# A change to a kernel

A Trainium2 kernel in raw Bass. Each change is traced through the code before it is run; then its result is given, and at the end why.

## The inputs

From the reference program:

~~~python
D_MODEL = 2048
BATCH = 1
SEQ = 256
DEPTH = 1
HEAD_DIM = 128
N_HEADS_A = 8
N_HEADS_B = 8
D_A = N_HEADS_A * HEAD_DIM
D_B = N_HEADS_B * HEAD_DIM
D_MIX = D_A + D_B
IDX_HEADS = 16
IDX_DIM = 64
DSA_TOPK_MAX = 256
MOBA_BLOCK = 256
MOBA_TOPK_MAX = 3
DSA_Q_CHUNK = 64
MOBA_Q_CHUNK = 16
RMS_EPS = 1e-6
NEG_INF = -1e30
COL_WIDTHS = [D_A, D_A, D_A, D_A,
              IDX_HEADS * IDX_DIM, IDX_DIM, IDX_HEADS,
              D_B, D_B, D_B, D_B]
D_IN = sum(COL_WIDTHS)
COL_SPLITS = [int(s) for s in np.cumsum(COL_WIDTHS)[:-1]]
D_MIX_2 = D_MODEL
RWKV_HEAD = 64
RWKV_WIDTH = D_MIX_2 // 2
RWKV_HEADS = RWKV_WIDTH // RWKV_HEAD
DECAY_LORA = 64
AAA_LORA = 64
GATE_LORA = 160
GN_EPS = 64e-5
QK_NOPE = 128
QK_ROPE = 64
V_HEAD = 128
MLA_WIDTH = D_MIX_2 - RWKV_WIDTH
MLA_HEADS = MLA_WIDTH // V_HEAD
Q_LORA = 512
KV_LORA = 512
ROPE_THETA = 10000.0
Q_BLOCK = 128
D_FF = 5632
CONV_W = 3
NORM_EPS = 1e-6
NEG_INF_2 = -1e30
D_IN_2 = sum(IN_SPLITS)
def setup_inputs(seed=0):
    out = dict(first_inputs(seed))
    for name, value in second_inputs(seed + 1).items():
        if name != "x":
            out[name + "_2"] = value
    return out
def setup_inputs(seed=0):
    import zlib
    import numpy as np
    out = dict(_drawn_inputs(seed))
    spreads = {}
    factors = {'b_ada': 5.589,
     'g_norm': 4.218,
     'q_norm_a': 8.0,
     'k_norm_a': 8.0,
     'k_norm_idx': 5.782,
     'q_norm_b': 8.0,
     'k_norm_b': 8.0,
     'rwkv_w2_2': 64.0,
     'rwkv_k_k_2': 27.481,
     'rwkv_gn_w_2': 16.184,
     'rwkv_gn_b_2': 45.61,
     'mla_q_norm_g_2': 8.0,
     'mla_kv_norm_g_2': 5.574,
     'ffn_conv_b_2': 27.61,
     'rwkv_k_a_2': 5.085,
     'rwkv_r_k_2': 3.729,
     'ffn_norm_g_2': 7.636}
    for name, (base, spread) in spreads.items():
        noise = np.random.default_rng([zlib.crc32(name.encode()), seed]).standard_normal(out[name].shape)
        drawn = base * np.exp(spread * noise) if base else spread * noise
        out[name] = jnp.asarray(drawn.astype(out[name].dtype))
    for name, factor in factors.items():
        out[name] = (out[name] * factor).astype(out[name].dtype)
    return out
~~~

## The kernel

This version passes the check below. Parts that the changes do not touch are left out, as marked.

~~~python
from contextlib import ExitStack
import numpy as np
import concourse.bass as bass
from concourse import mybir
F32 = mybir.dt.float32
F32R = mybir.dt.float32r
I32 = mybir.dt.int32
ALU = mybir.AluOpType
ACT = mybir.ActivationFunctionType
AX_X = mybir.AxisListType.X
ds = bass.ds
P = 128
L = 256
TT = L // P
D = 2048
KT = D // P
DH = 128
HEADS = 8
D_A = HEADS * DH
# ... lines 20 to 26 left out
SPAN = P + L
NSLOT = 4
PK = 4
PIECES = KT // PK
CH = 512
# ... lines 32 to 42 left out
MLA_W = HEADS * (DH + ROPE)
# ... lines 44 to 83 left out
class Steps:
    def __init__(self, sem, names):
        self.sem, self.names, self.at = sem, names, 0
    def mark(self, ins, name):
        assert self.names[self.at % len(self.names)] == name, (self.names[self.at % len(self.names)], name)
        self.at += 1
        ins.then_inc(self.sem, 1)
    def wait(self, eng, name, step):
        eng.wait_ge(self.sem, step * len(self.names) + (self.names.index(name) + 1))
def build(nc, a, out):
    ctx = ExitStack()
    with ctx:
        def sb(name, *shape, dt=F32):
            return ctx.enter_context(nc.sbuf_tensor(name, [P, *shape], dt))
        def sem(name):
            return ctx.enter_context(nc.semaphore(name))
        BANK = [ctx.enter_context(nc.psum_tensor(f"bank{i}", [P, 512], F32)) for i in range(8)]
        base = (nc.sbuf_base + 31) // 32 * 32
        ctx.enter_context(nc.sbuf_tensor("slab", [P, 52944], F32))
        def sb(name, off, *shape, dt=F32):
            return nc.alloc_sbuf_tensor_at(name, [P, *shape], dt, offset=base + 4 * off)
        X = sb("X", 0, TT, D)
        WR = sb("WR", 4096, NSLOT, PK * CH)
        WL = sb("WL", 4096, NSLOT, PK * CH, dt=F32R)
# ... lines 108 to 114 stand in the diff
        level0T = sb("level0T", 25216, P)[:]
        small = sb("small", 25344, 512)
        masks = sb("masks", 25856, 1216)
        causal_dist = masks[:, 0:SPAN]
        causal_mask = masks[:, SPAN:2 * SPAN]
        bias_a = masks[:, 2 * SPAN:3 * SPAN]
        slope = sb("slope", 27072, 2 * HEADS)
        ARENA = 25600
        arena = sb("arena", 27088, ARENA)
        diag = sb("diag", 52688, TT, P)
        used = [0]
        def at(off, *shape):
            n = int(np.prod(shape))
            assert off + n <= ARENA, (off, n)
            v = arena[:, off:off + n]
            used[0] = off + n
            if len(shape) == 1:
                return v
            names = "abcd"[:len(shape)]
            return v.rearrange(f"p ({' '.join(names)}) -> p {' '.join(names)}",
                               **{m: s for m, s in zip(names[1:], shape[1:])})
        def col(name, j=0, n=1):
            g, row, _ = VEC[name]
# ... lines 138 to 156 left out
        Z1 = at(4096, 2, TT, D_A)
        QT = at(8192, 2, HEADS, L)
        KTT = at(12288, 2, HEADS, L)
        XN = [at(o, D) for o in (5120, 19968)]
        rows = at(16384, 4, P)
        stage = at(16896, 2, TT, CH)
        square = at(18944, TT, CH)
        QI = at(19968, 8, L)
        S_sb = at(16896, 2, SPAN)
        Pr = at(17664, 2, SPAN)
        PTs = at(18432, 2, SPAN)
        KI = at(22016, TT, KW)
        KIT = at(23200, L)
        KIX = at(22176, TT, 2, P)
        KB = at(22688, 2, L)
        relu = at(23200, 2, CH)
        score = at(24224, SPAN)
        work = at(24608, SPAN)
        kin_g = at(24992, IDX_DIM)
        mod_row = at(4096, CH)
        CA = at(4608, KT, 32)
        ada_w = [at(8192 + PK * CH * i, PK * CH) for i in range(4)]
        gate_sum = at(19200, CH)
# ... lines 180 to 190 stand in the diff
        SH = at(8196, 4, L)
        S2, Pr2, PT2 = at(7168, 2, SPAN), at(7936, 2, SPAN), at(8704, 2, SPAN)
        CQ = at(9472, 4, LORA)
        YM = at(9472, TT, 1024)
        KPE = at(11520, TT, ROPE)
        CT = at(11648, 8, L)
        QN = at(13696, HEADS, L)
        KN = at(15744, HEADS, L)
        VM = at(17792, TT, 1024)
        QPE = at(19840, TT, 512)
        QPR = at(20864, TT, 512)
        QPT = at(21888, 4, L)
        KPX = at(22912, TT, 2, P)
        KPT = at(23424, 2, L)
        ang = at(23936, 2, TT, 32)
        turns = at(24064, 2, TT, 32)
        inv_freq = at(24192, 32)
        rope_tmp = at(24224, 4, 256)
        pos_i = arena[:, 25248:25250].bitcast(I32)
        pos = at(25250, 2)
        XN2 = at(13696, TT, D)
        hf2 = at(17792, 2, 2, L)
        hf3 = at(20864, 2, 2, L)
        cstat = small[:, 256:260]
        crstd = small[:, 260:264]
        half1 = sb("half1", 11264, 5120)
        RA = sb("RA", 16384, 2, 8, L)
        Lw = YR
        El, KKn = RA[:, 0], RA[:, 1]
        Bv = sb("Bv", 22528, 8, L)
# ... lines 221 to 261 left out
        AH = sb("AH", 27088 + 22576, 2, PK, L, dt=F32R)
        AL = sb("AL", 27088 + 13872, 2, PK, L, dt=F32R)
# ... lines 264 to 278 left out
        xT_ready, xT_taken = sem("xT_ready"), sem("xT_taken")
# ... lines 280 to 286 left out
        probsT_ready, probsT_taken, out_ready, out_taken = map(
            sem, ["probsT_ready", "probsT_taken", "out_ready", "out_taken"])
# ... lines 289 to 291 left out
        hi_ready, lo_ready, ht_ready, a_ready, c_wide = map(
            sem, ["hi_ready", "lo_ready", "ht_ready", "a_ready", "c_wide"])
# ... lines 294 to 318 left out
        def attention_pe(pe, heads, base, qk, v, Pr, PTs, beside=lambda h: None):
# ... lines 320 to 330 left out
            for h in range(heads):
# ... lines 332 to 334 left out
                for n, c0 in enumerate((0, P, 2 * P)):
                    last = pe.transpose(BANK[2 + h % 2][:, n * P:(n + 1) * P], Pr[:, h % 2, c0:c0 + P], ident[:])
# ... lines 337 to 341 left out
                if h >= 2:
                    pe.wait_ge(out_taken, 2 * (base + h - 1))
# ... lines 344 to 349 left out
        def attention_act(act, heads, base, S_sb, Pr, PTs, beside=lambda h: None):
            def exps(h):
# ... lines 352 to 354 left out
                for t, (c0, w) in enumerate(((0, P), (P, L))):
                    act.activation(Pr[:, h % 2, c0:c0 + w], S_sb[:, h % 2, c0:c0 + w], ACT.Exp,
                                   bias=nmax[:, 2 * h + t:2 * h + t + 1],
                                   accum_out=rowsum[:, 2 * h + t:2 * h + t + 1]).then_inc(probs_ready, 1)
            def turn(h):
# ... lines 360 to 362 left out
                act.activation(PTs[:, h % 2, :], BANK[2 + h % 2][:, 0:SPAN], ACT.Copy).then_inc(probsT_taken, 1)
# ... lines 364 to 370 left out
        def attention_dve(dve, own, heads, base, bias, coef, emit, S_sb, beside=lambda h: None):
            def maxima(h):
# ... lines 373 to 375 left out
                dve.scalar_tensor_tensor(out=S_sb[:, h % 2, :], in0=bias(h), scalar=coef(h),
# ... lines 377 to 379 left out
                for t, (c0, w) in enumerate(((0, P), (P, L))):
                    dve.tensor_reduce(nmax[:, 2 * h + t:2 * h + t + 1], S_sb[:, h % 2, c0:c0 + w], AX_X, ALU.max,
                                      negate=True).then_inc(max_ready, 1)
            def finish(h):
# ... lines 384 to 386 left out
                for t in range(TT):
                    emit(h, t, BANK[6 + h % 2][:, t * DH:(t + 1) * DH],
                         rsum_inv[:, 2 * h + t:2 * h + t + 1]).then_inc(out_taken, 1)
# ... lines 390 to 404 left out
        n_wo = n_gate + KT
        n_wag = n_wo + 4 * PIECES
# ... lines 407 to 416 left out
        def whole(n):
            return n_gate <= n < n_wo or n_low <= n < n_wo2
# ... lines 419 to 445 left out
        def low_part(eng, n, s, more, ready):
            w = (s, width_of(n), tiles_of(n))
            eng.wait_ge(hi_ready, more * 2 + (2 * nth(n) + s + 1))
            eng.tensor_tensor(half(WL, n % NSLOT, *w), half(WR, n % NSLOT, *w), half(WH, nth(n) % 2, *w),
                              ALU.subtract).then_inc(ready, 1)
# ... lines 451 to 471 left out
        def _(sp):
# ... lines 473 to 533 left out
            for k in range(KT):
                ada_row(n_gate + k, k, 2 * D)
            with sp.Fori(0, 4) as i:
                chunk(n_wo, w_out, i * CH, CH, shift=i * PIECES)
# ... lines 538 to 568 left out
            for s in range(2):
                for t in range(TT):
                    sp.wait_ge(fin_ready, TT * s + t + 1)
                    o = slice(s * D // 2, (s + 1) * D // 2)
# ... lines 573 to 575 left out
        def _(pool):
# ... lines 577 to 579 left out
            own.link(pool.memset(ident[:], 0.0))
            pool.affine_select(out=ident[:], in_=ident[:], compare_op=ALU.not_equal, fill=1.0, base=0,
# ... lines 582 to 591 left out
            for h in range(2 * HEADS):
                pool.memset(slope[:, h:h + 1], float(np.float32(2.0 ** (-8.0 * (h % HEADS + 1) / HEADS)))) \
# ... lines 594 to 604 left out
            lows(n_wo, n_wag)
# ... lines 606 to 689 left out
            for g in range(4):
                k = slice(8 + 2 * g, 10 + 2 * g)
                pool.wait_ge(y_hi, g + 1)
                pool.tensor_tensor(HL[:, k, :], YMT[:, 2 * g:2 * g + 2, :], HH[:, k, :], ALU.subtract).then_inc(ht_ready, 1)
# ... lines 694 to 699 left out
        CONSTS = 1 + 4 + 2 * HEADS + 1
        @block.tensor
        def _(pe):
# ... lines 703 to 719 left out
            def tok_chunk(n, pair, width, more=0, begin=lambda kk: None, rot=0):
                for q in range(PIECES):
                    wh, wl = view(WH, nth(n + q) % 2, width), view(WL, (n + q) % NSLOT, width)
                    for k in range(PK):
                        kk = q * PK + k
                        begin(kk)
                        split(n + q, k, more)
                        for t in range(TT):
                            o = slice(t * P, (t + 1) * P)
                            last = product(BANK[2 * pair + t][:, 0:width], (HH[:, (kk + rot) % KT, o], HL[:, (kk + rot) % KT, o]),
                                           (wh[:, k, :], wl[:, k, :]), kk == 0, kk == KT - 1)
                        done(k, last)
            def feat_chunk(n, pair, width, more=0, begin=lambda kk: None, pk=PK):
                for q in range(KT // pk):
                    wh, wl = view(WH, nth(n + q) % 2, width, pk), view(WL, (n + q) % NSLOT, width, pk)
                    for k in range(pk):
                        kk = q * pk + k
                        begin(kk)
                        split(n + q, k, more, pk)
                        for f in range(width // P):
                            o = slice(f * P, (f + 1) * P)
                            last = product(BANK[2 * pair + f // 2][:, (f % 2) * L:(f % 2 + 1) * L],
                                           (wh[:, k, o], wl[:, k, o]), (HH[:, kk, :], HL[:, kk, :]),
                                           kk == 0 and f % 2 == 0, kk == KT - 1)
                        done(k, last, pk)
            def wide_chunk(n, first, width, more=0, begin=lambda kk: None):
                for q in range(PIECES):
                    wh, wl = view(WH, nth(n + q) % 2, width), view(WL, (n + q) % NSLOT, width)
                    for k in range(PK):
                        kk = q * PK + k
                        begin(kk)
                        split(n + q, k, more)
                        for f in range(width // P):
                            o = slice(f * P, (f + 1) * P)
# ... lines 754 to 756 left out
                            last = pe.matmul(bank[:, 0:L], wl[:, k, o], HX[:, 0, kk, :], start=False, stop=kk == KT - 1,
                                             skip_group_check=True)
                        done(k, last)
            def ada_piece(n, k, bank):
                arrived(n)
                for g in range(4):
                    o = slice(32 * g, 32 * g + 32)
                    last = pe.matmul(bank[o, :], CW[:, k, :], WR[:, n % NSLOT, g * CH:(g + 1) * CH], start=k == 0,
                                     stop=k == KT - 1)
                last.then_inc(piece_done, 1)
            def mod_piece(n):
# ... lines 768 to 771 left out
                for g in range(4):
                    o = slice(32 * g, 32 * g + 32)
# ... lines 774 to 782 left out
            def piece(n, q, token, first, width):
                wh, wl = view(WH, nth(n) % 2, width), view(WL, n % NSLOT, width)
                for k in range(PK):
                    kk = q * PK + k
                    if kk % 2 == 0:
                        pe.wait_ge(ht_ready, kk // 2 + 1)
                    split(n, k)
                    if token:
                        for t in range(TT):
                            o = slice(t * P, (t + 1) * P)
                            last = product(BANK[first + t][:, 0:width], (HH[:, kk, o], HL[:, kk, o]),
                                           (wh[:, k, :], wl[:, k, :]), kk == 0, kk == KT - 1)
                    else:
                        for f in range(width // P):
                            o = slice(f * P, (f + 1) * P)
                            last = product(BANK[first + f // 2][:, (f % 2) * L:(f % 2 + 1) * L],
                                           (wh[:, k, o], wl[:, k, o]), (HH[:, kk, :], HL[:, kk, :]),
                                           kk == 0 and f % 2 == 0, kk == KT - 1)
                    done(k, last)
            def to_feature(src, g, first, base, scaled=False):
                bank = BANK[first + (base + g) % 2]
                if base + g >= 2:
                    pe.wait_ge(xT_taken, 2 * (base + g - 1))
                for f in range(2):
                    for t in range(TT):
                        o = bank[:, f * L + t * P:f * L + (t + 1) * P]
                        x = src[:, t, (2 * g + f) * P:(2 * g + f + 1) * P]
                        last = (pe.matmul(o, x, diag[:, t, :], start=True, stop=True) if scaled else
                                pe.transpose(o, x, ident[:]))
                last.then_inc(xT_ready, 1)
            def all_to_feature(src, kt, first, base):
                for g in range(kt // 2):
                    to_feature(src, g, first, base)
            def taken(ht, *turn):
                def begin(kk):
                    if kk % 2 == 0:
                        if turn and kk // 2 + 2 < 8:
                            turn[0](kk // 2 + 2)
                        pe.wait_ge(ht_ready, ht + kk // 2 + 1)
                return begin
            pe.wait_ge(consts_set, 1)
            pe.wait_ge(c_in, 16)
            pe.transpose(BANK[7][:, 0:KT], c_rows[0:KT, :], ident[0:KT, 0:KT]).then_inc(cT_ready, 1)
# ... lines 826 to 829 left out
            for g, r in enumerate(GROUP_ROWS):
                last = pe.transpose(BANK[6][:, g * P:g * P + r], rows[0:r, g, :], ident[0:r, 0:r])
            last.then_inc(colsT_ready, 1)
            pe.wait_ge(xn_ready, 2)
            for g in range(8):
                to_feature(X, g, 4, 0, scaled=True)
            for n in range(4, 8):
                mod_piece(n)
            for q in range(4):
                more = 8 * (q + 1)
                mod_cols(q)
                for i, (token, first, width) in enumerate(((False, 1, P), (False, 4, CH), (False, 6, CH), (True, 2, CH))):
# ... lines 842 to 845 left out
                    if q == 3 and i == 1:
                        pe.wait_ge(kiT_taken, 1)
                        for t in range(TT):
                            last = pe.transpose(BANK[0][:, t * P:t * P + P], KIT[:, t * P:(t + 1) * P], ident[:])
# ... lines 850 to 852 left out
            for lo in range(2):
                for t in range(TT):
                    last = pe.transpose(BANK[4][:, lo * L + t * P:lo * L + (t + 1) * P], KIX[:, t, lo, :], ident[:])
# ... lines 856 to 865 left out
            def index_from(s):
                def begin(kk):
                    if kk % 2 == 1:
                        index_step(s + kk // 2)
                return begin
            for b in range(2):
                for j in range(8):
                    if b == 0 and j == 0:
                        continue
                    if b == 0 and j == 1:
                        pe.wait_ge(kb_ready, 1)
                    pe.wait_ge(act_took, b * 16 + 6 + 2 * j - 2)
                    tok_chunk(n_br + PIECES * j, (j + 1) % 2, CH, more=b * (8 * PIECES),
                              **(dict(begin=index_from(8 * (j - 5))) if b == 0 and j in (5, 6) else {}))
                    if 1 <= j <= 4:
                        c = j - 1
                        pe.wait_ge(head_normed, b * 4 + c + 1)
                        for g in range(2):
                            for f in range(2):
                                for t in range(TT):
                                    h = 2 * g + f
                                    last = pe.transpose(BANK[4 + 2 * (c % 2) + g][:, f * L + t * P:f * L + (t + 1) * P],
                                                        stage[:, c % 2, t, h * P:(h + 1) * P], ident[:])
# ... lines 889 to 918 stand in the diff
            pe.wait_ge(xn_ready, 4)
            turn_x = lambda g: to_feature(X, g, 4, 16, scaled=True)
            turn_x(0)
            turn_x(1)
            wide_chunk(n_wag, 0, 3 * P, begin=taken(16, turn_x))
            for j in range(3):
                if j == 1:
                    pe.wait_ge(xT_taken, 2 * 24)
                elif j == 2:
                    pe.wait_ge(act_took, ACT_RKV + 2)
                tok_chunk(n_c + PIECES * j, 2 + (1 + j) % 2, C_WIDTH[j])
            def rkv_chunk(i, j):
                if not isinstance(i, int):
                    pe.wait_ge(raw_taken, i * 8 + (4 * j - 1))
                elif j == 0:
                    pe.wait_ge(raw_taken, 3)
                else:
                    pe.wait_ge(act_took, ACT_RKV + 6)
                wide_chunk(n_rkv + PIECES * j, 4 * j, CH, more=i * (2 * PIECES))
            for j in range(2):
                rkv_chunk(0, j)
            with pe.Fori(1, 3) as i:
                for j in range(2):
# ... lines 942 to 947 left out
            for g in range(4):
                for f in range(2):
                    for q in range(2):
                        rows_ = slice(64 * q, 64 * q + 64)
# ... lines 952 to 964 left out
            pe.wait_ge(xT_taken, 2 * 29)
# ... lines 966 to 996 left out
            pe.wait_ge(xT_taken, 2 * 31)
# ... lines 998 to 1029 left out
            attention_pe(pe, HEADS, 2 * HEADS,
# ... lines 1031 to 1035 left out
            pe.wait_ge(out_taken, 6 * HEADS)
            all_to_feature(YM, 8, 4, 31)
            pe.wait_ge(xT_taken, 2 * 35)
# ... lines 1039 to 1041 left out
            halves = (slice(0, N), slice(N, P))
# ... lines 1043 to 1139 left out
            def y_spread():
                pe.wait_ge(y_rstd_sq, 1)
                pe.wait_ge(sel_set, 1)
                for g in range(4):
                    o = slice(32 * g, 32 * g + 32)
                    pe.matmul(BANK[g][:, :], head_sel[o, :], y_scale[o, :], start=True, stop=True).then_inc(y_sum, 1)
            def out2_piece(m, begin=lambda kk: None):
# ... lines 1147 to 1149 left out
                for k in range(PK):
                    kk = q * PK + k
                    begin(kk)
                    split(n, k)
                    for t in range(TT):
                        o = slice(t * P, (t + 1) * P)
                        last = product(BANK[(4 + 2 * c) % 8 + t][:, :], (HH[:, kk, o], HL[:, kk, o]),
                                       (wh[:, k, :], wl[:, k, :]), kk == KT // 2, kk == KT // 2 - 1)
                    done(k, last)
            def attended(kk):
                if kk % 2 == 0:
                    pe.wait_ge(ht_ready, 24 + (kk - 8) // 2 + 1)
# ... lines 1162 to 1178 left out
            turn_x = lambda g: to_feature(X, g, 4, 35, scaled=True)
# ... lines 1180 to 1186 left out
            gate_up(0, begin=taken(28, turn_x))
            with pe.Fori(1, FF // CH) as i:
                gate_up(i)
            def down(g, first, final, more=0):
                pe.wait_ge(a_ready, more + (g + 1))
                for c in range(4):
# ... lines 1193 to 1196 left out
                    for k in range(PK):
                        split(n, k, more * PIECES)
                        for t in range(TT):
                            o = slice(t * P, (t + 1) * P)
# ... lines 1201 to 1210 left out
        def _(act):
            own = Chain(act, act_chain_s)
            act.dma_start(c_rows[0:KT, :], a["c"][0].rearrange("(a n) -> a n", n=P)).then_inc(c_in, 16)
            for t in range(TT):
                act.dma_start(X[:, t, :], a["x"][0, t * P:(t + 1) * P, :]).then_inc(x_in, 16)
            def high(n, more=0, first=lambda s: None):
                for s in range(2):
                    first(s)
                    if s == 0:
                        act.wait_ge(piece_in[n % NSLOT], more * (16 // NSLOT) + 16 * (n // NSLOT + 1))
                    if nth(n) >= 2 or not isinstance(more, int):
                        if s == 0:
                            act.wait_ge(half_done, more + (nth(n) - 1))
                        else:
                            act.wait_ge(piece_done, more + (SPLIT[nth(n) - 2] + 1))
                    w = (s, width_of(n), tiles_of(n))
                    act.activation(half(WH, nth(n) % 2, *w), half(WR, n % NSLOT, *w), ACT.Copy).then_inc(hi_ready, 1)
            def rest_then_next(n, more=0, following=True, rest=True):
                for q in (2, 3, 4, 5)[0 if rest else 2:4 if following else 2]:
                    high(n + q, more)
            def sqrt_of(dst, src):
                return act.activation(dst, src, ACT.Sqrt)
            def read_chunk(n, pair, dsts, func=ACT.Copy, more=0, width=CH, parts=P):
# ... lines 1234 to 1237 left out
            act.activation(cs, BANK[7][:, 0:KT], ACT.Silu).then_inc(cs_ready, 1)
# ... lines 1239 to 1243 left out
            for g in range(8):
                act.wait_ge(xT_ready, g + 1)
                act.activation(xT[:, 2 * g:2 * g + 2, :].rearrange("p f n -> p (f n)"), BANK[4 + g % 2][:, :],
                               ACT.Copy).then_inc(xT_taken, 2)
            def take_feature(dsts, base, gains=None):
                for g in range(len(dsts) // 2):
                    act.wait_ge(xT_ready, base + g + 1)
                    for f in range(2):
                        k = 2 * g + f
                        act.activation(dsts[k], BANK[4 + (base + g) % 2][:, f * L:(f + 1) * L], ACT.Copy,
                                       scale=gains[k] if gains else 1.0).then_inc(xT_taken, 1)
            def take_split(hf, groups, base, ht, n, gains=None, biases=None):
                for g in range(groups):
                    if g == 6:
                        high(n + 2)
                    act.wait_ge(xT_ready, base + g + 1)
                    if g >= 2:
                        act.wait_ge(ht_ready, ht + g - 1)
                    for f in range(2):
                        k = 2 * g + f
                        src = BANK[4 + (base + g) % 2][:, f * L:(f + 1) * L]
                        if biases:
                            ins = act.activation(hf[:, g % 2, f, :], src, ACT.Identity, bias=biases[k], scale=gains[k])
                        else:
                            ins = act.activation(hf[:, g % 2, f, :], src, ACT.Copy, scale=gains[k] if gains else 1.0)
                        ins.then_inc(xT_taken, 1)
                high(n + 3)
            for q in range(4):
                act.wait_ge(ada_done, 8 * (q + 1))
                act.activation(mod_row, BANK[0][:, :], ACT.Copy).then_inc(row_took, 1)
                high(n_in + 4 * q)
# ... lines 1275 to 1278 left out
                high(n_in + 4 * q + 1)
                if q == 3:
                    act.wait_ge(piece_done, n_in + 13)
                    act.activation(KIT, BANK[1][:, 0:L], ACT.Copy).then_inc(kiT_taken, 1)
                high(n_in + 4 * q + 2)
                high(n_in + 4 * q + 3)
            act.wait_ge(ki_ready, 1)
            for t in range(TT):
                act.activation(KI[:, t, :], BANK[0][:, t * P:t * P + KW], ACT.Copy).then_inc(act_took, 1)
            def take_queries(j):
                act.wait_ge(piece_done, n_in + 14 + j)
                for t in range(TT):
                    act.activation(QI[:, 4 * j + 2 * t:4 * j + 2 * t + 2, :].rearrange("p a n -> p (a n)"),
                                   BANK[4 + 2 * j + t][:, :], ACT.Copy).then_inc(act_took, 1)
            take_queries(0)
            high(n_br + PIECES)
# ... lines 1295 to 1297 left out
            high(n_br + PIECES + 1)
            act.wait_ge(kixT_ready, 1)
            act.activation(KB.rearrange("p a n -> p (a n)"), BANK[4][:, :], ACT.Copy).then_inc(kb_ready, 1)
# ... lines 1301 to 1307 left out
            for b in range(2):
                more = b * (8 * PIECES)
                for j in range(8):
                    n, pair = n_br + PIECES * j, (j + 1) % 2
                    scoring = b == 0 and j in (5, 6)
                    relus = lambda p: dict(first=lambda s: index_relu(8 * (j - 5) + 2 * p + s)) if scoring else {}
                    if b or j:
                        high(n + 2, more, **relus(0))
                        high(n + 3, more, **relus(1))
                    if 1 <= j <= 4:
                        act.wait_ge(head_var, b * 4 + j)
                        hr = hrstd[:, 8 * ((j - 1) % 2):8 * ((j - 1) % 2) + 8]
                        sqrt_of(hr, hr).then_inc(head_rstd, 1)
                    if (b == 0 or j < 7) and b + j:
                        high(n + 4, more, **relus(2))
                        high(n + 5, more, **relus(3))
                    if j < 4:
                        if j >= 2:
                            act.wait_ge(headT_ready, b * 4 + (j - 1))
                        read_chunk(n, pair, [stage[:, j % 2, t, :] for t in range(TT)], more=more)
                    elif j < 6:
                        read_chunk(n, pair, [V1[:, ds(b, 1), t, (j - 4) * CH:(j - 3) * CH].rearrange("p o n -> p (o n)")
                                             for t in range(TT)], more=more)
                    else:
                        read_chunk(n, pair, [Z1[:, ds(b, 1), t, (j - 6) * CH:(j - 5) * CH].rearrange("p o n -> p (o n)")
                                             for t in range(TT)], func=ACT.Silu, more=more)
                    if 1 <= j <= 4:
                        c = j - 1
                        act.wait_ge(headT_ready, b * 4 + c + 1)
                        dst = QT if c < 2 else KTT
                        for g in range(2):
                            h = 4 * (c % 2) + 2 * g
                            act.activation(dst[:, ds(b, 1), h:h + 2, :].rearrange("p o a n -> p (o a n)"),
                                           BANK[4 + 2 * (c % 2) + g][:, :], ACT.Copy,
# ... lines 1342 to 1355 stand in the diff
                    act.activation(junk[:, t, c * CH:(c + 1) * CH], X[:, t, c * CH:(c + 1) * CH], ACT.Square,
                                   accum_out=sq4[:, 4 * t + c:4 * t + c + 1]).then_inc(ssq_ready, 1)
            def norm_act(q):
                act.wait_ge(var_ready, q + 1)
                sqrt_of(rstd, rstd).then_inc(rstd_ready, 1)
            for c in range(4):
                rest_then_next(n_wo + PIECES * c, rest=c > 0)
                if c >= 1:
                    squares(c - 1, XN2, 0)
            squares(3, XN2, 0)
            for t in range(TT):
                act.dma_start(pos_i[:, t:t + 1], a["positions_2"][0, t * P:(t + 1) * P].rearrange("(p o) -> p o", o=1)) \
                   .then_inc(pos_in, 16)
            norm_act(1)
            take_split(hf2, 8, 16, 16, n_wag, [col("attn_norm_g_2", k) for k in range(KT)])
            act.wait_ge(ang_ready, 1)
            act.activation(ang.rearrange("p s t n -> p (s t n)"), turns.rearrange("p s t n -> p (s t n)"),
                           ACT.Sin).then_inc(trig_ready, 1)
            rest_then_next(n_wag, rest=False)
            for j in range(3):
                rest_then_next(n_c + PIECES * j)
                act.wait_ge(piece_done, n_c + PIECES * (j + 1))
                for t in range(TT):
                    for (b0, b1), which, (c0, c1) in C_PARTS[j]:
                        dst = KPE[:, t, :] if which == 2 else CQ[:, 2 * which + t, c0:c1]
                        ins = act.activation(dst, BANK[4 + 2 * ((1 + j) % 2) + t][:, b0:b1], ACT.Copy)
# ... lines 1382 to 1411 left out
            for part in range(4):
                dst, o = (QN, KN)[part // 2], 4 * (part % 2)
                act.wait_ge(lora_ready, part + 1)
                for t in range(TT):
                    act.activation(dst[:, o + 2 * t:o + 2 * t + 2, :].rearrange("p a n -> p (a n)"), BANK[t][:, :],
                                   ACT.Copy, scale=scale if part < 2 else 1.0).then_inc(act_took, 1)
                act.wait_ge(piece_done, n_uq + 2 * (part + 1))
                for t in range(TT):
                    if part < 2:
                        act.activation(QPE[:, t, part * 256:(part + 1) * 256], BANK[2 + t][:, 0:256], ACT.Copy,
                                       scale=scale).then_inc(act_took, 1)
                    else:
                        act.activation(VM[:, t, (part - 2) * CH:(part - 1) * CH], BANK[2 + t][:, :],
                                       ACT.Copy).then_inc(act_took, 1)
# ... lines 1426 to 1441 left out
            def gate_out(g):
# ... lines 1443 to 1448 left out
                act.activation(G[:, 2 * g:2 * g + 2, :].rearrange("p f n -> p (f n)"), BANK[g % 2][:, :],
                               ACT.Copy).then_inc(g_copied, 1)
            attention_act(act, HEADS, 2 * HEADS, S2, Pr2, PT2, lambda h: gate_out(h - 6) if h >= 6 else None)
            gate_out(2)
            gate_out(3)
            for g in range(4):
                act.wait_ge(xT_ready, 31 + g + 1)
                act.activation(YMT[:, 2 * g:2 * g + 2, :].rearrange("p f n -> p (f n)"), BANK[4 + (31 + g) % 2][:, :],
                               ACT.Copy).then_inc(xT_taken, 2)
            P_, A_ = Steps(pe_step, pe_names), Steps(act_step, act_names)
            S_, AS_ = Steps(pe_state, pe_state_names), Steps(act_state, act_state_names)
            def take(name, s, c, bank, c0, dst):
                P_.wait(act, f"{name}_{s}", c)
                A_.mark(act.activation(dst, BANK[4 * s + bank][:, c0:c0 + dst.shape[1]], ACT.Copy), f"{name}_{s}")
            def take_state(m, c):
                for s in range(2):
# ... lines 1465 to 1467 left out
                    AS_.mark(act.activation(dst, heads4(BANK[4 * s + 2][:, c0:c0 + 4 * N]), ACT.Copy), f"{name}_{s}")
# ... lines 1469 to 1486 left out
            for g in range(4):
                act.activation(HH[:, 8 + 2 * g:10 + 2 * g, :], YMT[:, 2 * g:2 * g + 2, :], ACT.Copy).then_inc(y_hi, 1)
            high(n_wo2)
# ... lines 1490 to 1492 left out
            high(n_wo2 + 1)
            act.wait_ge(y_var, 1)
            sqrt_of(y_scale, y_scale).then_inc(y_rstd_sq, 1)
            high(n_wo2 + 2)
            for g in range(4):
# ... lines 1498 to 1501 left out
                if g >= 1:
                    high(n_wo2 + 2 + g)
            for m in range(6, 4 * PIECES + 2):
                if m - 2 in WO2_END[:3]:
                    squares(WO2_END.index(m - 2), XN3, 8)
                high(n_wo2 + m)
# ... lines 1508 to 1510 left out
            take_split(hf4, 8, 35, 28, n_gu, [col("ffn_norm_g_2", k) for k in range(KT)])
# ... lines 1512 to 1528 left out
        def _(dve):
# ... lines 1530 to 1540 left out
            def make_diag(q):
                dve.wait_ge(rstd_ready, q + 1)
                for t in range(TT):
                    dve.tensor_scalar(diag[:, t, :], ident[:], rstd[:, t:t + 1], None, ALU.mult).then_inc(xn_ready, 1)
            def ht_split(hf, groups, base, first):
                for g in range(groups):
                    k = slice(first + 2 * g, first + 2 * g + 2)
                    dve.wait_ge(xT_taken, 2 * (base + g + 1))
                    own.link(dve.tensor_copy(HH[:, k, :], hf[:, g % 2]))
                    dve.tensor_tensor(HL[:, k, :], hf[:, g % 2], HH[:, k, :], ALU.subtract).then_inc(ht_ready, 1)
            def spread_c(dst):
                dve.tensor_copy(dst, cs.unsqueeze(2).to_broadcast([P, KT, 32])).then_inc(c_wide, 1)
# ... lines 1553 to 1567 left out
            for q in range(4):
                o = slice(4 * q, 4 * q + 4)
                dve.wait_ge(mod_cols_ready, q + 1)
                own.link(dve.tensor_tensor(two_rows(mod[:, 0:2 * KT])[:, :, o],
                                           BANK[0][:, 0:8].rearrange("p (j h) -> p h j", h=2),
                                           two_rows(col("b_ada", 0, 2 * KT))[:, :, o], ALU.add))
                dve.scalar_tensor_tensor(out=gs[:, o], in0=mod[:, KT + 4 * q:KT + 4 * q + 4], scalar=1.0,
                                         in1=col("g_norm", 4 * q, 4), op0=ALU.add, op1=ALU.mult).then_inc(mod_ready, 1)
                for g in (2 * q, 2 * q + 1):
                    k = slice(2 * g, 2 * g + 2)
                    dve.wait_ge(x_scaled, 2 * (g + 1))
                    own.link(dve.tensor_copy(HH[:, k, :], xT[:, k, :]))
                    dve.tensor_tensor(HL[:, k, :], xT[:, k, :], HH[:, k, :], ALU.subtract).then_inc(ht_ready, 1)
# ... lines 1581 to 1632 left out
                    own.link(dve.tensor_tensor(gt, gt, eq, ALU.add))
                    own.link(dve.tensor_scalar(gt, gt, -1.0, -NEG, ALU.add, ALU.mult))
                    own.link(dve.tensor_tensor(gt, gt, causal_dist[:, c0:c0 + w], ALU.add))
            for b in range(2):
                for j in range(4):
                    s = stage[:, j % 2]
                    flat = s.rearrange("p t n -> p (t n)")
                    sq = square.rearrange("p t n -> p (t n)")
                    dve.wait_ge(act_took, b * 16 + 6 + 2 * (j + 1))
                    own.link(dve.tensor_tensor(sq, flat, flat, ALU.mult))
                    hs, hr = hss[:, 8 * (j % 2):8 * (j % 2) + 8], hrstd[:, 8 * (j % 2):8 * (j % 2) + 8]
                    own.link(dve.tensor_reduce(hs, sq.rearrange("p (g n) -> p g n", n=DH), AX_X, ALU.add))
                    inverse_mean(hr, hs, DH).then_inc(head_var, 1)
                    dve.wait_ge(head_rstd, b * 4 + j + 1)
                    for g in range(8):
                        v = s[:, g // 4, (g % 4) * DH:(g % 4 + 1) * DH]
                        last = dve.tensor_scalar(v, v, hr[:, g:g + 1], None, ALU.mult)
                    last.then_inc(head_normed, 1)
                if b == 0:
                    choose_keys()
            dve.wait_ge(piece_done, n_gate)
            spread_c(CW[:, :, :])
            def emit(h, t, o, inv):
# ... lines 1656 to 1664 stand in the diff
                o = gate_row[:, g * CH:(g + 1) * CH]
# ... lines 1666 to 1672 stand in the diff
                    add_gate(3)
                dve.wait_ge(piece_done, n_wo + PIECES * (c + 1))
                dve.wait_ge(gate_took, c + 1)
                for t in range(TT):
                    xc = X[:, t, c * CH:(c + 1) * CH]
                    own.link(dve.tensor_tensor(wo_tmp[:, t, :], BANK[2 * (c % 2) + t][:, :],
                                               gate_row[:, c * CH:(c + 1) * CH], ALU.mult))
                    dve.tensor_tensor(xc, xc, wo_tmp[:, t, :], ALU.add).then_inc(x_updated, 1)
            norm_dve(1)
            make_diag(1)
            for j in range(32):
                own.mark(dve.memset(inv_freq[:, j:j + 1], float(np.float32(10000.0) ** np.float32(-j / 32.0))))
            dve.wait_ge(pos_in, 32)
            own.mark(dve.tensor_copy(pos, pos_i))
            own.wait()
            flat = lambda v: v.rearrange("p t n -> p (t n)")
            two_pi = 2 * np.pi
            c1 = 6.28125
            c2 = float(np.float32(int((two_pi - c1) * 2 ** 21) / 2 ** 21))
            c3 = float(two_pi - c1 - c2)
            magic = 1.5 * 2 ** 23
            for part in range(2):
                th, nt = ang[:, part], turns[:, part]
# ... lines 1696 to 1707 left out
            ht_split(hf2, 8, 16, 0)
# ... lines 1709 to 1717 left out
            own.link(dve.tensor_tensor(SH[:, 0:3, :], RAW[:, 0:3, 0:L], RAW[:, 0:3, 1:L + 1], ALU.subtract))
# ... lines 1719 to 1724 left out
            def rotate(dst, src, t, heads, emit=None):
# ... lines 1726 to 1732 left out
                return (dve.tensor_tensor(dst[:, :, 0:32], tmp[0], tmp[1], ALU.subtract),
# ... lines 1734 to 1745 left out
            with dve.Fori(0, 3) as i:
                own.enter(i, 4)
                for j in range(2):
# ... lines 1749 to 1752 left out
                    own.link(dve.tensor_tensor(SH, RAW[:, :, 0:L], RAW[:, :, 1:L + 1], ALU.subtract))
# ... lines 1754 to 1775 left out
            own.link(dve.tensor_tensor(e4, e4, small[:, 296:328].unsqueeze(2).to_broadcast([P, 32, C]), ALU.subtract))
            own.link(dve.tensor_tensor(fac, end_s, mid_s, ALU.subtract))
            own.link(dve.tensor_tensor(fac[:, :, 0:NCH - 1], fac[:, :, 0:NCH - 1], mid_s[:, :, 1:NCH], ALU.add))
            dve.tensor_copy(small[:, 505:506], small[:, 328:329]).then_inc(fac_raw, 1)
            dve.tensor_tensor(fl(Lw[:, :, :]), fl(El), fl(Lw[:, :, :]), ALU.subtract).then_inc(decay_summed, 1)
            dve.wait_ge(act_took, ACT_RKV + 14)
            for t in range(TT):
                x, y = rotate(QPR[:, t, :].rearrange("p (h n) -> p h n", n=ROPE),
                              QPE[:, t, :].rearrange("p (h n) -> p h n", n=ROPE), t, HEADS)
# ... lines 1785 to 1819 left out
            attention_dve(dve, own, HEADS, 2 * HEADS, lambda h: causal_mask, lambda h: 1.0, emit2, S2,
# ... lines 1821 to 1871 left out
            for g in range(4):
# ... lines 1873 to 1876 left out
                k = slice(2 * g, 2 * g + 2)
                own.link(dve.tensor_tensor(two(YR, g), two(YR, g), two(G, g), ALU.mult))
                own.link(dve.tensor_copy(HH[:, k, :], YR[:, k, :]))
                dve.tensor_tensor(HL[:, k, :], YR[:, k, :], HH[:, k, :], ALU.subtract).then_inc(g_took, 2)
# ... lines 1881 to 1887 left out
            ht_split(hf4, 8, 35, 0)
# ... lines 1889 to 1892 left out
            def split_hidden(g, dyn=None):
                tile = AC[:, PK * g:PK * (g + 1), :] if dyn is None else AC[:, ds(dyn * (2 * PK) + PK * g, PK), :]
                own.link(dve.tensor_copy(AH[:, g % 2], tile))
                dve.tensor_tensor(AL[:, g % 2], tile, AH[:, g % 2], ALU.subtract).then_inc(a_ready, 1)
# ... lines 1897 to 1959 left out
            for s in range(2):
                for t in range(TT):
                    o = slice(s * D // 2, (s + 1) * D // 2)
# ... lines 1963 to 1983 left out
~~~

## The check

Each version is built for the chip and then run in the instruction-level simulator with its race detector on. The run must end, and the outputs must be finite and agree with the reference within bounds. A version can fail by a data race, a semaphore race, a deadlock, NaN or inf, wrong values, a read of memory that it has not written, or a refusal by the build. The simulator fills memory that was never written with NaN and refuses most reads of bytes that still belong to an earlier tile.

## Change 1, to the kernel above

~~~diff
--- before.py
+++ after.py
@@ -108,7 +108,6 @@
         WH = sb("WH", 12288, 2, PK * CH, dt=F32R)
         HX = sb("HX", 16384, 2, KT, L, dt=F32R)
         HH, HL = HX[:, 0], HX[:, 1]
-        CW = sb("CW", 16384, KT, 32)
         YR = sb("YR", 20480, 8, L)
         cols = sb("cols", 24576, 4 * P)
         ident = sb("ident", 25088, P)
@@ -180,11 +179,13 @@
         xT = at(0, KT, L)
         c_rows = at(16896, P)
         gate_row = at(19968, D)
+        CW = at(24224, KT, 32)
         group_col = ident[:].rearrange("p (g m) -> p g m", m=32)[:, :, 0]
         half_col = small[:, 400:402]
         ones = level0T
         wo_tmp = at(10752, 2, CH)
-        hf1 = at(16896, 2, 2, L)
+        Y_TURNS = (7, 9, 11, 13)
+        y_bank = lambda g: BANK[1] if g < 4 else BANK[4 + g % 2]
         RKV = at(0, 24, L)
         HWA, HG0, HG1 = (at(6144 + 256 * i, L) for i in range(3))
         RAW = at(7168, 4, L + 1)
@@ -889,30 +890,47 @@
                         last.then_inc(headT_ready, 1)
             pe.wait_ge(c_wide, 2)
             pe.wait_ge(act_took, ACT_RKV)
+            def turn_y(g):
+                if g < 4:
+                    pe.wait_ge(out_taken, 4 * (g + 1))
+                    if g:
+                        pe.wait_ge(ht_ready, 8 + g)
+                else:
+                    if g == 4:
+                        pe.wait_ge(out_taken, 4 * HEADS)
+                    pe.wait_ge(ht_ready, 8 + g - 1)
+                for f in range(2):
+                    for t in range(TT):
+                        last = pe.transpose(y_bank(g)[:, f * L + t * P:f * L + (t + 1) * P],
+                                            Z1[:, g // 4, t, (2 * (g % 4) + f) * P:(2 * (g % 4) + f + 1) * P], ident[:])
+                last.then_inc(xT_ready, 1)
             def gate_piece(h):
                 ada_piece(n_gate + h, h, BANK[0])
+                if h in Y_TURNS:
+                    turn_y(Y_TURNS.index(h))
             attention_pe(pe, 2 * HEADS, 0,
                          lambda h, t: [(QT[:, h // HEADS, h % HEADS, t * P:(t + 1) * P],
                                         KTT[:, h // HEADS, h % HEADS, 0:(t + 1) * P])],
                          lambda h, k: V1[:, h // HEADS, k, (h % HEADS) * DH:(h % HEADS + 1) * DH], Pr, PTs,
                          gate_piece)
-            pe.wait_ge(out_taken, 4 * HEADS)
-            def turn_y(g):
-                to_feature(Z1[:, g // 4], g % 4, 4, 8 + g // 4 * 4)
             def gate_chunk(g):
                 o = slice(32 * g, 32 * g + 1)
                 if g >= 2:
                     pe.wait_ge(gate_took, g - 1)
                 pe.matmul(BANK[6 + g % 2][:, :], ones[o, :], gate_sum[o, :], start=True, stop=True).then_inc(gate_ready, 1)
-            turn_y(0)
-            turn_y(1)
             pe.wait_ge(row_took, 5)
-            gate_chunk(0)
-            gate_chunk(1)
+            def y_turned(kk):
+                if kk in (2, 4, 6, 8):
+                    turn_y(kk // 2 + 3)
+                if kk == 10:
+                    gate_chunk(0)
+                    gate_chunk(1)
+                if kk % 2 == 0:
+                    pe.wait_ge(ht_ready, 8 + max(kk // 2 + 1, 4))
             for c in range(4):
                 if c >= 2:
                     pe.wait_ge(x_updated, 2 * (c - 1))
-                tok_chunk(n_wo + PIECES * c, c % 2, CH, **(dict(begin=taken(8, turn_y)) if c == 0 else {}))
+                tok_chunk(n_wo + PIECES * c, c % 2, CH, **(dict(begin=y_turned) if c == 0 else {}))
                 if c == 0:
                     gate_chunk(2)
                     gate_chunk(3)
@@ -1342,14 +1360,25 @@
                                            scale=qgain[:, ds(b + (0 if c < 2 else 2), 1)]).then_inc(headT_taken, 1)
             act.wait_ge(piece_done, n_gate)
             act.dma_start(gate_row, a["b_ada"][0:1, 2 * D:3 * D].to_broadcast([P, D])).then_inc(bgate_in, 16)
+            def take_y(g):
+                act.wait_ge(xT_ready, 8 + g + 1)
+                act.activation(HH[:, 2 * g:2 * g + 2, :].rearrange("p k n -> p (k n)"), y_bank(g)[:, :],
+                               ACT.Copy).then_inc(xT_taken, 2)
             def gate_then_high(h):
+                if h in Y_TURNS:
+                    take_y(Y_TURNS.index(h))
                 if h == 2 * HEADS - 1:
                     act.wait_ge(piece_done, n_gate + KT)
                     act.activation(gate_sum, BANK[0][:, :], ACT.Copy).then_inc(row_took, 1)
                 if h >= 2 * HEADS - 2:
                     high(n_wo + h - (2 * HEADS - 2))
             attention_act(act, 2 * HEADS, 0, S_sb, Pr, PTs, gate_then_high)
-            take_split(hf1, 8, 8, 8, n_wo)
+            take_y(4)
+            take_y(5)
+            high(n_wo + 2)
+            take_y(6)
+            take_y(7)
+            high(n_wo + 3)
             def squares(c, junk, base):
                 for t in range(TT):
                     act.wait_ge(x_updated, base + 2 * c + t + 1)
@@ -1656,9 +1685,19 @@
                 b, hh = h // HEADS, h % HEADS
                 z = Z1[:, b, t, hh * DH:(hh + 1) * DH]
                 return dve.scalar_tensor_tensor(out=z, in0=o, scalar=inv, in1=z, op0=ALU.mult, op1=ALU.mult)
+            def split_y(g):
+                k = slice(2 * g, 2 * g + 2)
+                dve.wait_ge(xT_taken, 2 * (8 + g + 1))
+                dve.tensor_tensor(HL[:, k, :], y_bank(g)[:, :].rearrange("p (k n) -> p k n", k=2), HH[:, k, :],
+                                  ALU.subtract).then_inc(ht_ready, 1)
+            def split_early(h):
+                if h in Y_TURNS:
+                    split_y(Y_TURNS.index(h))
             attention_dve(dve, own, 2 * HEADS, 0,
                           lambda h: bias_a if h < HEADS else causal_dist,
-                          lambda h: slope[:, h:h + 1], emit, S_sb)
+                          lambda h: slope[:, h:h + 1], emit, S_sb, split_early)
+            for g in range(4, 8):
+                split_y(g)
             dve.wait_ge(bgate_in, 16)
             def add_gate(g):
                 dve.wait_ge(gate_ready, g + 1)
@@ -1666,7 +1705,6 @@
                 dve.tensor_tensor(o, o, BANK[6 + g % 2][:, :], ALU.add).then_inc(gate_took, 1)
             add_gate(0)
             add_gate(1)
-            ht_split(hf1, 8, 8, 0)
             for c in range(4):
                 if c == 1:
                     add_gate(2)
~~~

### Trace

1. Hunks in order.
- `CW` leaves absolute word 16384, the start of `HX`, and becomes `at(24224, KT, 32)`: 512 words of the arena, 24224 to 24736.
- `hf1` goes. `Y_TURNS = (7, 9, 11, 13)` and `y_bank` come: BANK[1] for g below 4, otherwise BANK[4 + g % 2].
- PE: a new `turn_y`, called in `gate_piece` for g = 0..3 and in `y_turned` for g = 4..7. Gate chunks 0 and 1 move to kk == 10. Semaphores: `out_taken`, `ht_ready`, `xT_ready`.
- ACT: `take_y` copies the bank straight into `HH` and adds 2 to `xT_taken`. `take_split(hf1, ...)` is unrolled away.
- DVE: `split_y` writes `HL` from the bank and `HH`. `split_early` enters the attention; groups 4..7 follow it. `ht_split(hf1, ...)` goes.

2. `CW` bytes. The printed arena names covering 24224 to 24736 are `score` (24224 to 24608), `work` (24608 to 24992) and `rope_tmp` (24224 to 25248). `relu` ends at 24224 and `kin_g` begins at 24992. Could the key choice still use `score`? `choose_keys()` runs on DVE at b == 0; then come the whole b == 1 trips with chained waits and `dve.wait_ge(piece_done, n_gate)`, and only then `spread_c(CW[:, :, :])`. The index work is long past by then. The PE reads `CW` after `pe.wait_ge(c_wide, 2)`, so bytes and name have a writer.

3. The other end of `CW`. Its last reader is ada piece 15. DVE reaches the rope code only after `piece_done` n_wo + 16, later on the same PE stream. `AH` also covers part of it, in the FFN. Lines 138 to 156 and the body of `choose_keys` are left out; no printed name is live there during the attention.

4. `HH` and `HL` during the attention. Their last readers were the `n_br` chunks. ACT waits `piece_done, n_gate` before the attention, and DVE waits the same. `CW` no longer lies in `HH`, so `take_y(0)` at head 7 does not destroy the weights that ada pieces 8..15 read. The move and the early writes agree.

5. Which bank is free? Ada sums use BANK[0], probability transposes BANK[2 + h % 2], outputs BANK[6 + h % 2]. The score banks are left out. The second attention places `gate_out` in BANK[g % 2] beside itself, which points to 4 and 5 for scores. BANK[1] was last filled by j = 7 (pair 0) and read by the Silu; `pe.wait_ge(act_took, ACT_RKV)` stands before the attention.

6. Early turns by number. g = 0 at h = 7 waits `out_taken` 4, heads 0 and 1, and reads Z1 columns of heads 0 and 1. g = 1 at h = 9 waits 8, heads 2 and 3. g = 3 at h = 13 waits 16, heads 6 and 7. Each head adds 2, so counts and columns match. g = 4..7 read `Z1[:, 1, ...]` after `out_taken` 32, all sixteen heads.

7. Reuse of BANK[1]. Both ACT and DVE now read it, so is `xT_taken` enough? It is not what the PE uses: turn g waits `ht_ready` 8 + g. `ht_ready` is 8 after the x groups, and `split_y(g-1)` raises it to 8 + g. That subtraction itself waited `xT_taken` 2 * (8 + g), set by the ACT copy. The two readers are ordered after each other and both precede the next transpose. The Trainium skill's PSUM page makes two engines reading one bank and quadrant together an error; this chain excludes it.

8. Can the three engines block during the attention? The PE turn at 7 needs heads 0 and 1, ACT at 7 needs the PE turn, DVE at 7 needs ACT, and the PE at 9 needs DVE at 7. The visible PE line already demands head h - 2 before the output of h, so the PE side asks for nothing newer. The exact place of `beside(h)` is left out on all three engines. A loop would form if DVE met it before maxima that ACT demands before its own `beside(h)`. The printed lines do not show such a placement, so this remains a risk.

9. Output projection, c = 0, banks 0 and 1. `row_took` 5 frees BANK[0]. At kk = 0, `begin` waits `ht_ready` 8 + max(1, 4) = 12, so `split_y(3)` has read BANK[1] before the first product overwrites it. kk = 2: turn 4 into BANK[4], after `out_taken` 32 and `ht_ready` 11. kk = 4: turn 5 into BANK[5], `ht_ready` 12. kk = 6: turn 6 into BANK[4], `ht_ready` 13, so `split_y(4)` is done. kk = 8: turn 7 into BANK[5], `ht_ready` 14. Scores in banks 4 and 5 were consumed before the outputs counted in 32.

10. Is each k ready when multiplied? kk = 8 waits 13 (group 4), kk = 10 waits 14, kk = 12 waits 15, kk = 14 waits 16. Below 8, groups 0..3 are covered by 12. Every HH/HL pair is written before use.

11. ACT against PE after the attention. ACT goes take 4, take 5, high(n_wo+2), take 6, take 7, high(n_wo+3). Takes 4 and 5 need turns at kk = 2 and 4, in pieces 0 and 1, whose highs were made at h = 14 and 15. high(n_wo+2) needs piece 0 finished; the PE gets through piece 0 with `ht_ready` no higher than 12. Turn 7 at kk = 8 stands before `split` of piece 2 and needs `split_y(5)`, after take 5. Take 7 needs turn 7, already issued; high(n_wo+3) needs piece 1. No cycle.

12. Gate chunks. At kk = 10 banks 6 and 7 are free through `out_taken` 32. DVE reaches `add_gate(0)` after `split_y(7)`, which needs turn 7 at kk = 8 and ACT's take 7. The PE then waits for `gate_took` only after c = 0. `bgate_in` is still awaited before `gate_row` is used.

13. Transition to the next norm. `xT_ready` is 16 and `xT_taken` 32 as before, `ht_ready` 16. `turn_x(0)` waits only `xT_taken` 30 for BANK[4], while DVE also read that bank in `split_y(6)`. The `ht_ready` 16 wait at kk = 14 already precedes it on the PE. BANK[5] closes with the same wait.

14. Operands. `take_y` reads 512 fp32 PSUM words and writes contiguous F32R SBUF, the kind of output `high` writes in `WH`. `split_y` has one PSUM tensor input and one SBUF input, with SBUF output; the skill's PSUM page allows VectorE one PSUM input. HL is the transposed y less the same rounded HH, so the values carry over. `split_y` stands outside `own`, yet no DVE neighbour reads `HL`.

15. Weighing. Counts, banks and bytes close wherever lines are printed. The riskiest new access is the product into BANK[1] at kk = 0 after DVE's direct read, closed by `pe.wait_ge(ht_ready, 8 + max(kk // 2 + 1, 4))`. What remains is the hidden placement of `beside`, a deadlock if wrong, and any hidden tenant of 24224 to 24736. The forecast is a pass.

Verdict before the run: it passes the check (chance of passing: 82 in 100).

### Result

The version passed the check. It also gave the right result on a Trainium2 chip.

## Why change 1 passed

A near version failed with a data race:

~~~text
PsumBankConflict: PSUM bank conflict (core 0): PE WRITE(bank1) and the earlier DVE READ(bank1) both use PSUM bank 1, partitions 0-31, and nothing orders them: the earlier instruction is DVE instruction #321 and engine PE is only synchronized with DVE instructions through #320.
Prior Instruction I-12021 : DVE TensorTensor wait:S[xT_taken]>=24 out=[dt.float32r@HX_53_set+5632:[[8192, 128], [1, 512]]] in=[dt.float32@bank1_set:[[512, 128], [1, 512]], dt.float32r@HX_53_set+1536:[[8192, 128], [1, 512]]] op=AluOpType.subtract  update:S[ht_ready]++1
[cut]
~~~

From that version to this one:

~~~diff
--- before.py
+++ after.py
@@ -927,5 +927,5 @@
                     gate_chunk(1)
                 if kk % 2 == 0:
-                    pe.wait_ge(ht_ready, 8 + kk // 2 + 1)
+                    pe.wait_ge(ht_ready, 8 + max(kk // 2 + 1, 4))
             for c in range(4):
                 if c >= 2:
~~~

The weakest place is the first product of the output projection. `tok_chunk(n_wo, 0, ...)` writes BANK[0] and BANK[1] at kk = 0, and BANK[1] is also where `y_bank(g)` puts groups 0 to 3. DVE now subtracts straight from that bank in `split_y`, so ACT's copy alone does not free it.

In the passing version, `begin` at kk = 0 waits `ht_ready` for 8 + max(1, 4) = 12. That value needs the increment of `split_y(3)`, the last reader of BANK[1].

The near version waits there for 8 + 0 + 1 = 9. `turn_y(3)` had already waited for 11, which covers `split_y(2)` only. The message names the uncovered reader: a DVE subtract from bank1 waiting `xT_taken` >= 24 = 2 * (8 + 3 + 1), with `HL` offset 5632 - 4096 = 1536 = 6 * 256, so k = 6, group 3. PE's write conflicts with it because PE is synchronized only through #320, and the read is #321.

The operands at kk = 0 were ready; what lacked protection was the bank. The code fixes the order, and the message and the Trainium skill's PSUM page give the rule: two engines must not use one bank and quadrant unordered. The page says such a collision is a hardware error on the chip; the near version on a chip is not run.

The trace in hindsight. Step 9 decided it: `ht_ready` 12 at kk = 0 puts `split_y(3)` before the first product. Step 7 supplies the ordering of the two readers, and step 15 names the exact access on which the near version failed. Step 5's "points to 4 and 5 for scores" was a guess from left-out lines, and step 9's claim about consumed scores leans on it. Step 8 left the placement of `beside` open, and steps 2 and 3 left hidden tenants of 24224 to 24736 open. The simulator pass settles these doubts for the checker, and the right result on a chip is consistent with it.

To carry over. When a change makes a second engine read a PSUM bank directly, check that the next matmul into that bank waits for that reader's last increment, even if the matmul's own operands need only an earlier count.
